# A change to a kernel

A Trainium2 kernel in raw Bass. Each change is traced through the code before it is run; then its result is given, and at the end why.

## The inputs

From the reference program:

~~~python
D_MODEL = 1024
BATCH = 1
SEQ = 256
DEPTH = 2
DEC_BATCH = 1
DEC_SEQ = 1024
PAST_LEN = 256
GRID_W = 64
EPS = 1e-6
ADA_CHUNKS = 6
DN_HEADS = 4
DN_DK = 128
DN_DV = 128
DN_CONV = 3
DN_CHUNK = 64
QK_WIDTH = DN_HEADS * DN_DK
V_WIDTH = DN_HEADS * DN_DV
POOL_WINDOWS = (2, 4, 8, 16)
POOL_GROUPS = 4
POOL_WIDTH = D_MODEL // 2
POOL_GW = POOL_WIDTH // POOL_GROUPS
OFF_Z = 2 * QK_WIDTH + V_WIDTH
OFF_AB = OFF_Z + V_WIDTH
OFF_POOL = OFF_AB + 4 * DN_HEADS
MIX0_IN = OFF_POOL + POOL_WIDTH
HY_WIDTH = D_MODEL
HY_ORDER = 2
HY_SHORT = 3
HY_EMB = 33
HY_BANDS = (HY_EMB - 1) // 2
HY_FFN = 64
HY_MAX_DECAY = math.log(1e-2) / 0.3
HY_MIN_DECAY = math.log(1e-2) / 1.5
FFN_HIDDEN = 2816
FFN_CONV = 3
kernel_name = 'hybrid_deltanet_pool_hyena_diffusion_step'
~~~

The reference program's inputs, by name, type and shape:

~~~text
x_prompt: float32 [1, 256, 1024]
x_sample: float32 [1, 1024, 1024]
state_l0_fwd: float32 [1, 4, 128, 128]
state_l0_bwd: float32 [1, 4, 128, 128]
c: float32 [1, 1024]
c_ctx: float32 [1024]
l0_ada_w: float32 [1024, 6144]
l0_ada_b: float32 [6144]
l0_norm1: float32 [1024]
l0_w_in: float32 [1024, 2576]
l0_dn_conv_w: float32 [3, 1536]
l0_dn_a_log: float32 [2, 4]
l0_dn_dt_bias: float32 [2, 4]
l0_dn_norm_w: float32 [128]
l0_pool_w: float32 [4, 128, 128]
l0_pool_scale: float32 [512]
l0_w_out: float32 [1024, 1024]
l0_norm2: float32 [1024]
l0_ffn_up: float32 [1024, 5632]
l0_ffn_conv_w: float32 [3, 3, 2816]
l0_ffn_conv_b: float32 [2816]
l0_ffn_down: float32 [2816, 1024]
l1_ada_w: float32 [1024, 6144]
l1_ada_b: float32 [6144]
l1_norm1: float32 [1024]
l1_w_in: float32 [1024, 3072]
l1_hy_short_w: float32 [3, 3072]
l1_hy_short_b: float32 [3072]
l1_hy_w1: float32 [33, 64]
l1_hy_b1: float32 [64]
l1_hy_w2: float32 [64, 64]
l1_hy_b2: float32 [64]
l1_hy_w3: float32 [64, 64]
l1_hy_b3: float32 [64]
l1_hy_w4: float32 [64, 4096]
l1_hy_freq: float32 [64]
l1_hy_bias: float32 [2, 1024]
l1_w_out: float32 [1024, 1024]
l1_norm2: float32 [1024]
l1_ffn_up: float32 [1024, 5632]
l1_ffn_conv_w: float32 [3, 3, 2816]
l1_ffn_conv_b: float32 [2816]
l1_ffn_down: float32 [2816, 1024]
final_norm: float32 [1024]
~~~

## The kernel

This version passes the check below. Parts that the changes do not touch are left out, as marked.

~~~python
import math
from contextlib import ExitStack
import concourse.bass as bass
import numpy as np
from concourse import mybir
F32 = mybir.dt.float32
F32R = mybir.dt.float32r
ALU = mybir.AluOpType
ACT = mybir.ActivationFunctionType
AX = mybir.AxisListType
P = 128
D = 1024
KD = D // P
NS, NP_ = 1024, 256
N = NS + NP_
# ... lines 16 to 21 left out
HEADS = 4
GRID_W = 64
ROWS = NS // GRID_W
# ... lines 25 to 34 left out
NCH = D // HC
# ... lines 36 to 65 left out
        for a, n, _ in GROUPS:
# ... lines 67 to 81 left out
    lo, hi = math.log(1e-2) / 1.5, math.log(1e-2) / 0.3
# ... lines 83 to 117 left out
    def __init__(self, sem, names, rounds=1, before=0):
        self.sem, self.names, self.rounds, self.before = sem, list(names), rounds, before
# ... lines 120 to 122 left out
    def at(self, step, round_=0):
        return self.before + round_ * len(self.names) + self.index[step] + 1
    def end(self):
        return self.before + self.rounds * len(self.names)
    def did(self, step, round_=0):
        self.made += 1
        assert self.before + self.made == self.at(step, round_), (self.names, step, round_, self.made)
        return self.sem, 1
def build(nc, A, OUT):
    with ExitStack() as ctx:
        def sem(name):
            return ctx.enter_context(nc.semaphore(name))
        pieces = []
        PS = ctx.enter_context(nc.psum_tensor("PS", [P, 8, 512], F32))
        PSF = PS[:, :, :].rearrange("p b n -> p (b n)")
        class Region:
            def __init__(self, a, b):
                self.a, self.b = a, b
            def take(self, *shape, dtype=F32):
                n = math.prod(shape)
                self.a = -(-self.a // 8) * 8
                assert self.a + n <= self.b, (self.a, n, self.b)
                pieces.append(nc.alloc_sbuf_tensor_at(f"piece{len(pieces)}", [P, n], dtype, offset=BASE + 4 * self.a))
                v = pieces[-1][:, :]
                self.a += n
                if len(shape) == 2:
                    v = v.rearrange("p (a b) -> p a b", b=shape[1])
                if len(shape) == 3:
                    v = v.rearrange("p (a b c) -> p a b c", b=shape[1], c=shape[2])
                return v
            def half(self, *shape):
                v = self.take(*shape, dtype=F32R)
                return v, v.bitcast(F32)
        XT_AT, HT_AT = 0, KD * N
        FIX_AT = HT_AT + 2 * KD * NH
        W_AT = FIX_AT + 1400
# ... lines 159 to 161 left out
        HH, HH32, HL = HHW[:, :, 0:N], HHW32[:, :, 0:N], HLW[:, :, 0:N]
        fix = Region(FIX_AT, W_AT)
        VC = fix.take(VTILES * P)
        ident = fix.take(P)
# ... lines 166 to 173 left out
        def psum(bank, n):
            return PSF[:, bank * 512:bank * 512 + n]
# ... lines 176 to 190 left out
            def at(self, k):
                return self.sem, self.before + 16 * k
        def ended(eng, *which):
            for s in which:
                eng.wait_ge(s.sem, s.end())
# ... lines 196 to 212 left out
        def _(sp):
            for dst, k in ((ident, 0), (ones, 1)):
                sp.dma_start(dst, A["k_squares"][:, k * P:(k + 1) * P]).then_inc(s_const, 16)
            for j, name in enumerate(("c", "c_ctx")):
                src = A[name].rearrange("a b -> (a b)") if name == "c" else A[name]
                sp.dma_start(CR[:, j, :], src.rearrange("(p k) -> p k", p=P)).then_inc(s_cond, 16)
            sp.wait_ge(ve0.sem, ve0.at("zero_rows"))
            for name, rows in VECTORS:
                src = A[name]
                src = src if len(src.shape) == 1 else (src.rearrange("a b -> (a b)") if len(src.shape) == 2 else src.rearrange("a b c -> (a b c)"))
                width = min(P, src.shape[0])
                src = src.rearrange("(r c) -> r c", c=width)
                at, done = VCOL[name], 0
# ... lines 226 to 259 left out
        def load_x(r, slots, pairs):
            XR = [r.take(D) for _ in range(slots)]
            SQX = [r.take(D) for _ in range(2)]
            s_x = [sem(f"x_landed{slots}_{i}") for i in range(slots)]
# ... lines 264 to 268 left out
            def fetch(eng, t):
                if t >= slots:
                    eng.wait_ge(pe.sem, pe.at("hi", t - slots))
                    eng.wait_ge(ac.sem, ac.at("square", t - slots))
                src = A["x_sample"][0, t * P:(t + 1) * P, :] if t < NS // P else A["x_prompt"][0, t * P - NS:(t + 1) * P - NS, :]
                eng.dma_start(XR[t % slots], src).then_inc(s_x[t % slots], 16)
            def turn(eng, t):
                eng.wait_ge(s_x[t % slots], 16 * (t // slots + 1))
                for half, who in ((0, ve), (1, ac)):
                    if t >= len(pairs):
                        eng.wait_ge(who.sem, who.at(("lo", "hi")[half], t - len(pairs)))
                    for k in range(4):
                        kk = 4 * half + k
                        m = eng.transpose(PS[:, bank(t) + half, k * P:(k + 1) * P], XR[t % slots][:, kk * P:(kk + 1) * P], ident)
                    m.then_inc(*pe.did(("lo", "hi")[half], t))
            def low_channels(eng, t):
                eng.wait_ge(pe.sem, pe.at("lo", t))
                eng.tensor_copy(XT[:, 0:4, t * P:(t + 1) * P], PS[:, bank(t), :].rearrange("p (k t) -> p k t", t=P)).then_inc(*ve.did("lo", t))
# ... lines 287 to 293 left out
                eng.wait_ge(pe.sem, pe.at("hi", t))
# ... lines 295 to 303 left out
        NA, LANES = 4, 4
# ... lines 305 to 310 left out
        def _(sp):
            for n in range(NA):
                for t in ((0, 1, 2), (3, 4, 5), (6, 7), (8, 9))[n]:
                    x_fetch(sp, t)
                src = A["l0_ada_w"].rearrange("(p k) n -> p k n", k=KD)[:, :, n * 512:(n + 1) * 512]
# ... lines 316 to 321 left out
        def _(pe):
            pe.wait_ge(ve00.sem, ve00.at("wide"))
            def rows(n):
                pe.wait_ge(s_aw[n % RAWS], 16 * (n // RAWS + 1))
                if n >= 2:
                    pe.wait_ge(veR.sem, veR.at("rows", n - 2))
# ... lines 328 to 332 left out
                pe.wait_ge(veR.sem, veR.at("rows", n))
# ... lines 334 to 346 left out
        def _(ve):
            def rows(n):
                ve.wait_ge(peA.sem, peA.at("rows", n))
                if n >= 2:
                    ve.wait_ge(peT0.sem, peT0.at("turn", n - 2))
                ve.tensor_copy(AR[n % 2], PS[:, 2 + n % 2, :]).then_inc(*veR.did("rows", n))
# ... lines 353 to 365 left out
        prev = [pe0, ve0, ve00, ac0, peA, peT0, veR, veM] + x_steps
        LO_ON_VE = (2, 5, 7)
        W_FREE = (W_AT, W_AT + 3 * N)
        def norm(prev, x_ready, squares, which, shift, early, order=range(KD)):
# ... lines 370 to 422 left out
            def _(eng):
# ... lines 424 to 428 left out
                for k in range(KD + 1):
# ... lines 430 to 435 left out
                    if k - 1 in LO_ON_VE:
                        eng.wait_ge(ac3.sem, ac3.at(f"p{k - 1}"))
                        for (a, n, j), g in zip(GROUPS, "sp"):
                            eng.scalar_tensor_tensor(HL[:, k - 1, a:a + n], T[(k - 1) % 4][:, a:a + n], shift(k - 1, j), HH32[:, k - 1, a:a + n],
                                                     ALU.add, ALU.subtract).then_inc(*ve2.did(f"lo_{g}{k - 1}"))
            @program("po")
            def _(eng):
# ... lines 443 to 448 left out
                for k in po_tiles:
                    eng.wait_ge(ac3.sem, ac3.at(f"hi{k}"))
                    eng.tensor_tensor(HL[:, k, :], T[k % 4], HH32[:, k, :], ALU.subtract).then_inc(*po.did(f"lo{k}"))
            return [pe, poS, ac, ac2, ac3, ve, ve2, po], wait_lo
        def first_norm(prev, shift, early):
# ... lines 454 to 476 left out
            def _(eng):
                ended(eng, *prev)
                eng.activation(SS, SS, ACT.Sqrt, scale=1.0 / D, bias=eps).then_inc(*ac2.did("root"))
                early["ac"](eng)
                for k in range(KD):
                    eng.wait_ge(ve2.sem, ve2.at(f"p{k}"))
                    for (a, n, j), g in zip(GROUPS, "sp"):
                        dst = (HH[:, k] if k in LO_ON_VE else T[k % 4])[:, a:a + n]
                        eng.activation(dst, T[k % 4][:, a:a + n], ACT.Identity, bias=shift(k, j)).then_inc(*ac3.did(f"{g}{k}"))
                    if k not in LO_ON_VE:
                        eng.wait_ge(ac3.sem, ac3.at(f"p{k}"))
                        eng.activation(HH[:, k, :], T[k % 4], ACT.Copy).then_inc(*ac3.did(f"hi{k}"))
            @program("ve")
            def _(eng):
                eng.wait_ge(ac2.sem, ac2.at("root"))
                ended(eng, *prev)
                eng.reciprocal(SS, SS).then_inc(*ve.did("inv"))
                eng.wait_ge(ve.sem, ve.at("inv"))
                eng.tensor_tensor(DIAG, over(ident, NT), bcast(SS, P), ALU.mult).then_inc(*ve.did("diag"))
                eng.wait_ge(pe.sem, pe.end())
                for k in range(KD + 1):
# ... lines 498 to 503 left out
                    if k - 1 in LO_ON_VE:
                        eng.wait_ge(ac3.sem, ac3.at(f"p{k - 1}"))
                        for (a, n, j), g in zip(GROUPS, "sp"):
                            eng.scalar_tensor_tensor(HL[:, k - 1, a:a + n], T[(k - 1) % 4][:, a:a + n], shift(k - 1, j), HH32[:, k - 1, a:a + n],
                                                     ALU.add, ALU.subtract).then_inc(*ve2.did(f"lo_{g}{k - 1}"))
            @program("po")
            def _(eng):
                early["po"](eng)
                for k in po_tiles:
                    eng.wait_ge(ac3.sem, ac3.at(f"hi{k}"))
# ... lines 514 to 526 stand in the diff
                pe = steps("pe_w", ["used"], count)
                ac = steps("ac_w", ["hi"], count)
                po = steps("po_w", ["lo"], count)
                def load(self, eng, i, src, shape):
# ... lines 531 to 537 stand in the diff
                    if i >= count:
                        return
# ... lines 540 to 556 stand in the diff
            xh, xl = halves_of
            for n_, (w, x) in enumerate(((wh, xh), (wh, xl), (wl, xh))):
                for b, (a, n) in enumerate(chunks):
                    m = eng.matmul(PS[:, bank + b, 0:n], w, x[:, a:a + n], start=first and n_ == 0, stop=last and n_ == 2)
            return m
        def mod(layer, part):
            return lambda k, j: MOD[:, layer, 8 * part + k, j:j + 1]
        def mixer_even(before_norm, prev, h_ready, early):
            x_r = Region(XT_AT, HT_AT)
            PO, KT = x_r.take(HEADS, N), x_r.take(HEADS, N)
            r = Region(W_AT, ARENA - 256)
            QT, VT = r.take(HEADS, N), r.take(HEADS, N)
            late_at = r.a
            late = Region(r.a, r.a + 8712)
            ring_at = Region(r.a, r.a + 6144)
            r.a += 6144
            PADN = N + 4
            PAD, CV = r.take(PADN), r.take(PADN)
# ... lines 575 to 579 left out
            OT = Region(XT_AT, HT_AT).take(HEADS, N)
            top = Region(W_AT, W_AT + 2 * HEADS * N)
            GAP = 8
            WU = GAP + NS + GAP + NP_ + GAP
            UPAD, PA, PB, INV = top.take(WU), top.take(WU), top.take(WU), top.take(N)
# ... lines 585 to 588 left out
            w_in = A["l0_w_in"].rearrange("(k p) n -> p k n", p=P)
# ... lines 590 to 597 left out
            ring = weight_ring(ring_at, n_t)
            NB, PER, ADA_TILES = 2 * (13 - NA), 3, 7
            BW = [Region(W_AT + 5248 + 2048 * i, W_AT + 5248 + 2048 * (i + 1)).take(KD, 256) for i in range(2)]
            BR = [Region(W_AT + 9344 + 256 * i, W_AT + 9344 + 256 * (i + 1)).take(256) for i in range(2)]
# ... lines 602 to 606 left out
            def fetch_half(eng, h):
                if h >= 2:
                    eng.wait_ge(peB.sem, peB.at("rows", h - 2))
                layer, m = divmod(NA + h // 2, 12)
                at = m * 512 + h % 2 * 256
                eng.dma_start(BW[h % 2], A[f"l{layer}_ada_w"].rearrange("(p k) n -> p k n", k=KD)[:, :, at:at + 256]).then_inc(s_aw[h % 2], 16)
            def half_rows(eng, h):
                eng.wait_ge(s_aw[h % 2], 16 * (h // 2 + 2))
                if h >= 2:
                    eng.wait_ge(acBr.sem, acBr.at("rows", h - 2))
# ... lines 617 to 619 left out
                m.then_inc(*peB.did("rows", h))
            def half_columns(eng, h):
                eng.wait_ge(acBr.sem, acBr.at("rows", h))
# ... lines 623 to 625 left out
                m.then_inc(*peBt.did("turn", h))
            def half_leaves(eng, h):
                eng.wait_ge(peB.sem, peB.at("rows", h))
                if h >= 2:
                    eng.wait_ge(peBt.sem, peBt.at("turn", h - 2))
                eng.activation(BR[h % 2], PS[:, 6 + h % 2, 0:256], ACT.Copy).then_inc(*acBr.did("rows", h))
            def modulation(eng):
# ... lines 633 to 641 left out
                for i in range(1, 2):
                    layer, second = divmod(i, 2)
# ... lines 644 to 646 left out
                for i in range(1, 2):
                    layer, second = divmod(i, 2)
# ... lines 649 to 780 left out
            def _(eng):
                for i, (kind, g, _) in enumerate(tiles):
# ... lines 783 to 814 left out
                    for a, n, j in GROUPS:
                        src = PSF[:, 1536 * (i % 2) + a:1536 * (i % 2) + a + n]
# ... lines 817 to 842 left out
            def _(eng):
# ... lines 844 to 846 left out
                for g, w in enumerate(WINDOWS):
                    eng.wait_ge(ac.sem, ac.at("p", g))
                    src = UPAD
                    for i in range(doubled[g]):
# ... lines 851 to 857 left out
                        src = dst
# ... lines 859 to 871 left out
                for i in range(12):
# ... lines 873 to 884 left out
                    for k in range(3):
                        wcol = vec("l0_dn_conv_w", 12 * k + pos[kind] + g)
                        src, dst = PAD[:, k:k + PADN - 2], CV[:, 1:PADN - 1]
# ... lines 888 to 907 left out
                eng.tensor_scalar(BT, BT, 1.0, None, ALU.add).then_inc(*veG.did("one"))
                eng.wait_ge(veG.sem, veG.at("one"))
# ... lines 910 to 916 left out
                eng.tensor_tensor(HL[:, 4 + g, :], PO[:, g, :], HH32[:, 4 + g, :], ALU.subtract).then_inc(*poP.did("lo", g))
# ... lines 918 to 949 left out
            def chunk(it, d):
                first, count = (0, NS // P) if it < NS // P else (NS // P, NP_ // P)
# ... lines 952 to 1055 left out
            def _(eng):
                ended(eng, *part1, *part2)
                eng.wait_ge(s_small, 64)
                for stage, d, it in SCHEDULE:
                    pe, ve, ac, po, bf, cc, c = pe_d[d], ve_d[d], ac_d[d], po_d[d], B[d], C[d], chunk(it, d)
                    v = int(stage[1:]) if stage[1:].isdigit() else 0
                    def tt(step, out, a, b, op):
# ... lines 1063 to 1215 left out
            def _(eng):
                ended(eng, *part3)
                def out_step(i, k, first, last):
                    eng.wait_ge(*((poH.sem, poH.at("lo", k)) if k < HEADS else (poP.sem, poP.at("lo", k - 4))))
# ... lines 1220 to 1238 left out
                first, last = HEADS, HEADS - 1
# ... lines 1240 to 1266 left out
            def _(eng):
# ... lines 1268 to 1276 left out
                for i in range(HEADS):
                    eng.wait_ge(veH.sem, veH.at(f"mul{i}2"))
                    eng.activation(HH[:, i, :], OT[:, i, :], ACT.Copy).then_inc(*acHi.did("hi", i))
# ... lines 1280 to 1282 left out
            def _(eng):
                ended(eng, *part3)
                eng.wait_ge(s_zb, 32)
                for i in range(HEADS):
                    eng.wait_ge(acH.sem, acH.at("sq", i))
                    eng.scalar_tensor_tensor(OT[:, i, :], OT[:, i, :], vec("l0_dn_norm_w"), ZT[:, i, :], ALU.mult, ALU.mult).then_inc(*veH.did(f"gate{i}"))
# ... lines 1289 to 1291 left out
                def diagonal(i):
                    if i >= 2:
                        eng.wait_ge(peHb.sem, peHb.at("b", 3 * (i - 2) + 2))
                    eng.tensor_tensor(DIAG[i % 2], over(ident, NT), bcast(SS[:, NT * i:NT * (i + 1)], P), ALU.mult).then_inc(*veH.did(f"diag{i}"))
# ... lines 1296 to 1309 left out
                for i, m in enumerate(OUT_ORDER):
# ... lines 1311 to 1313 left out
                    for a, n, j in GROUPS:
                        at = 1536 * (i % 2) + a
                        eng.scalar_tensor_tensor(XT[:, m, a:a + n], PSF[:, at:at + n], MOD[:, 0, 16 + m, j:j + 1],
# ... lines 1317 to 1319 left out
            def _(eng):
                ended(eng, *part3)
                ring_out.lo(eng, 1)
                for i in range(HEADS):
                    eng.wait_ge(acHi.sem, acHi.at("hi", i))
                    eng.tensor_tensor(HL[:, i, :], OT[:, i, :], HH32[:, i, :], ALU.subtract).then_inc(*poH.did("lo", i))
                for i in range(2, KD):
                    ring_out.lo(eng, i)
            part4 = [peH, peHb, acH, acHr, acHi, veH, poH]
# ... lines 1329 to 1355 stand in the diff
                    m.then_inc(*ring.pe.did("used", i))
# ... lines 1357 to 1367 stand in the diff
                ended(eng, *prev)
                eng.wait_ge(*x_back)
                for i in range(KD):
                    eng.wait_ge(ring.pe.sem, ring.pe.at("used", i))
                    for a, n, j in GROUPS:
                        at = 1536 * (i % 2) + a
                        eng.scalar_tensor_tensor(XT[:, i, a:a + n], PSF[:, at:at + n], MOD[:, layer, 16 + i, j:j + 1],
# ... lines 1375 to 1378 left out
            return x_ready, range(KD), w_free, [ring.pe, ring.ac, ring.po, ve], out_rows, ring, ve
# ... lines 1380 to 1382 left out
        def conv_glu(layer, x_in, order, w_free, prev, out_rows, ring_before, x_steps, tail=None):
            order = list(order)
            r = Region(W_AT, ARENA)
# ... lines 1386 to 1391 left out
            sq_r = Region(squares_at, r.a)
            SQ = [sq_r.take(N), sq_r.take(N)]
            DIAG = Region(squares_at + N, squares_at + 2 * N).take(NT, P)
            CV, RS = r.take(N), r.take(N)
            GRID = (ROWS + 2) * (GRID_W + 2)
            PAD = r.take(GRID + NP_ + 2)
            if layer == 0:
                QW = r.take(KD, P)
                assert r.a <= W_AT + LATE + OUT_EVEN + 1024
            r.a = W_AT + LATE + OUT_EVEN + 1024
            HI1, LO1, RAW = r.half(1024), r.half(1024), r.take(1024)
            HI0, LO0 = r.half(1024), r.half(1024)
            SSQ, BA, BG = r.take(NT), r.take(2), r.take(2)
            SQ.append(Region(HT_AT + (KD - EARLY_U) * NH, HT_AT + (KD - EARLY_U + 1) * NH).take(N))
            inner = PAD[:, 0:GRID].rearrange("p (r c) -> p r c", c=GRID_W + 2)[:, 1:ROWS + 1, 1:GRID_W + 1]
            line = PAD[:, GRID + 1:GRID + 1 + NP_]
# ... lines 1408 to 1431 left out
            veU = steps("ve_norm_u", [f"c{q}" for q in range(KD)] + [f"d{q}" for q in range(KD)] + sum([[f"s{q}", f"p{q}"] for q in range(KD)], []))
# ... lines 1433 to 1527 left out
            def shape(item):
# ... lines 1529 to 1532 left out
            def _(eng):
                ended(eng, *w_free)
                for i, (kind, j, m) in enumerate(items):
                    if kind == "d":
                        a, b = GROUPS_OF[j][0] * P, (GROUPS_OF[j][-1] + 1) * P
                        src = down[a:b, m * 2 * P:(m + 1) * 2 * P].rearrange("(k p) n -> p k n", p=P)
                    else:
                        c = (HIDDEN if kind == "g" else 0) + j * P
                        src = upv[:, :, c:c + P]
# ... lines 1542 to 1545 left out
                            eng.wait_ge(peQ.sem, peQ.at("rows", q - 1))
# ... lines 1547 to 1550 left out
            def turn(eng, q):
                eng.wait_ge(acQ.sem, acQ.at("rows", q))
                at_ = P + 2 * (q // 2)
                eng.matmul(PS[:, 6 + q % 2, at_:at_ + 2], QR[q % 2], SEL, start=True, stop=True).then_inc(*peQt.did("turn", q))
# ... lines 1555 to 1594 left out
                        eng.wait_ge(po.sem, po.at("lo", tiles[-1]))
# ... lines 1596 to 1615 left out
                        eng.wait_ge(peQ.sem, peQ.at("rows", q))
                        if q >= 2:
                            eng.wait_ge(peQt.sem, peQt.at("turn", q - 2))
# ... lines 1619 to 1646 left out
                        eng.wait_ge(ac.sem, ac.at("hi", j))
                        (_, hh), (hl, _) = HIDS[j % SLOTS]
                        eng.tensor_tensor(hl, CV, hh, ALU.subtract).then_inc(*po.did("lo", j))
            @program("ve")
            def _(eng):
                ended(eng, *prev)
                eng.memset(PAD, 0.0).then_inc(*veZ.did("pad"))
                for i, (kind, j, mp) in enumerate(items):
# ... lines 1655 to 1669 left out
                    if kind == "a":
# ... lines 1671 to 1675 left out
                            eng.wait_ge(po.sem, po.at("lo", j - 1))
# ... lines 1677 to 1679 left out
                        for k in range(9):
                            w = vec(w_name, k * KH + j)
                            src = grid[:, k // 3:k // 3 + ROWS, k % 3:k % 3 + GRID_W]
# ... lines 1683 to 1687 left out
                        for k in range(3):
                            w = vec(w_name, (3 + k) * KH + j)
                            src, dst = PAD[:, GRID + k:GRID + k + NP_], CV[:, NS:N]
# ... lines 1691 to 1721 left out
        JOBS = [(c, order) for c in range(NCH) for order in range(2)]
# ... lines 1723 to 1749 left out
        N_TREE = 20
# ... lines 1751 to 1760 left out
        N_FOLD = 14
# ... lines 1762 to 1813 left out
        def mixer_hyena(before_norm, prev, h_ready, early):
# ... lines 1815 to 1825 left out
            HD = r.take(NPOS)
            PADN = N + 4
            ring_from = r.a
            ring_at, r.a = Region(r.a, r.a + 5 * 1024), r.a + 5 * 1024
            PAD, CV = r.take(PADN), [r.take(PADN) for _ in range(2)]
            STG = r.take(NT, P)
            m_r = Region(XT_AT, HT_AT)
            FEAT, ARG, TMP, RED, MLPW = m_r.take(NPOS), m_r.take(512), m_r.take(512), [m_r.take(512) for _ in range(2)], m_r.take(3, FFN64)
            n_t, nj = 6 * NCH, len(JOBS)
# ... lines 1835 to 1837 left out
            filt_dram = {"s": nc.dram_tensor("filters_s", (len(JOBS), P, 17, HC), F32, kind="Internal").ap(),
                         "p": nc.dram_tensor("filters_p", (len(JOBS), P, 5, HC), F32, kind="Internal").ap()}
            s_x, s_mlp, s_k, s_c = sem("x_spilled"), sem("mlp_landed"), sem("hyena_tables_landed"), sem("hyena_chunk_landed")
# ... lines 1841 to 1843 left out
            ALL_LEAVES = [(g, l) for g in "sp" for l in range(len(LEAVES[g]) + 1)]
# ... lines 1845 to 1878 left out
            place = {(id(st), step, rnd): q for q, (st, step, rnd) in enumerate(small)}
# ... lines 1880 to 1886 left out
            def leaf_slot(f, g, l):
                count = f * len(ALL_LEAVES) + ALL_LEAVES.index((g, l))
# ... lines 1889 to 1895 left out
            def _(eng):
# ... lines 1897 to 1911 left out
                for n in range(n_t + 1):
# ... lines 1913 to 1917 left out
                    if n in LEAF_AT:
                        f = LEAF_AT[n]
                        for q, (g, l) in enumerate(ALL_LEAVES):
# ... lines 1921 to 1924 left out
                            rows = 1 if last else 2
# ... lines 1926 to 1944 left out
            def _(eng):
                def mlp(f, c):
# ... lines 1947 to 1949 left out
                    src = FEAT if f == 0 else HD
# ... lines 1951 to 1983 left out
                def turn(n):
                    eng.wait_ge(veW.sem, veW.at("c2", n))
                    for tt in range(NT):
                        at = 1 + tt * P + (2 if tt >= NS // P else 0)
                        m = eng.transpose(PS[:, 3 * (n % 2) + tt // 4, (tt % 4) * P:(tt % 4 + 1) * P], CV[n % 2][:, at:at + P], ident)
                    m.then_inc(*peT.did("t", n))
# ... lines 1990 to 2025 left out
            def _(eng):
# ... lines 2027 to 2034 left out
                def leaf(f, g, l):
# ... lines 2036 to 2039 left out
                    buf, stored, count = leaf_slot(f, g, l)
# ... lines 2041 to 2089 left out
            def _(eng):
# ... lines 2091 to 2101 left out
                    eng.tensor_scalar(TMP[half], ARG[half], 1 / (2 * math.pi), MAGIC, ALU.mult, ALU.add).then_inc(*ve.did("turns", i))
                    eng.wait_ge(ve.sem, ve.at("turns", i))
                    eng.tensor_scalar(TMP[half], TMP[half], MAGIC, None, ALU.subtract).then_inc(*ve.did("whole", i))
                    eng.wait_ge(ve.sem, ve.at("whole", i))
                    eng.scalar_tensor_tensor(ARG[half], TMP[half], -TWO_PI_HI, ARG[half], ALU.mult, ALU.add).then_inc(*ve.did("hi", i))
                    eng.wait_ge(ve.sem, ve.at("hi", i))
                    if i >= 2:
                        eng.wait_ge(acM.sem, acM.at("sin", i - 2))
                    eng.scalar_tensor_tensor(red[half], TMP[half], -TWO_PI_LO, ARG[half], ALU.mult, ALU.add).then_inc(*ve.did("lo", i))
                    eng.wait_ge(ve.sem, ve.at("lo", i))
# ... lines 2112 to 2128 left out
                for n in range(n_t + 1):
# ... lines 2130 to 2136 left out
                    if n < n_t:
# ... lines 2138 to 2141 left out
                        for k in range(3):
                            wcol = vec("l1_hy_short_w", 24 * k + col)
                            src, dst = PAD[:, k:k + PADN - 2], CV[n % 2][:, 1:PADN - 1]
# ... lines 2145 to 2171 left out
            Z, X = [z_0, mid.take(NT, HC)], mid.take(NT, HC)
            QUEUE = [(c + i, order) for c in range(0, NCH, 2) for order in range(2) for i in range(2)]
            assert len(QUEUE) == nj
            XB = [X] * (nj - 1) + [Z[0]]
            turns = [k for k, (c, order) in enumerate(QUEUE) if order]
# ... lines 2177 to 2181 left out
            peZ, peI, acC, veC, veU, smC = {}, {}, {}, {}, {}, {}
            veT0 = steps("ve_conv_first_tree", [f"zt{i}" for i in range(N_TREE)])
            veT = steps("ve_conv_tree", [f"zt{i}" for i in range(N_FOLD)], nj - 1)
            acZ = steps("ac_conv_turned", sum([[f"n{l + 1}", f"w{l}"] for l, _, _ in PAIRS], []), nj - 1)
            ORDER = {"s": (2, 3, 4, 5, 6, 7, 0, 1), "p": (0, 1)}
            BACK = [("s", 2), ("s", 3), ("p", 0), ("p", 1)] + [("s", l) for l in ORDER["s"][2:]]
# ... lines 2188 to 2197 left out
            peO, acO, veO = steps("pe_turn", ["t0", "t1"], NCH), steps("ac_turn", ["hi0", "hi1"], NCH), steps("ve_turn", ["lo0", "lo1"], NCH)
# ... lines 2199 to 2208 left out
            def wait_conv_bank(eng, g, k, kind, l):
                item = ORDER[g].index(l) + (len(ORDER[g]) if kind == "i" else 0) - N_BANKS[g]
                if item >= len(ORDER[g]):
                    eng.wait_ge(acC[g].sem, acC[g].at(f"i{ORDER[g][item - len(ORDER[g])]}", k))
                elif item >= 0:
                    eng.wait_ge(veC[g].sem, veC[g].at(taken(g, ORDER[g][item]), k))
                elif k:
                    before = [l_ for l_ in ORDER[g] if bank_of(g, "i", l_) == bank_of(g, kind, l)][-1]
                    eng.wait_ge(acC[g].sem, acC[g].at(f"i{before}", k - 1))
            def first_loads(eng):
# ... lines 2219 to 2226 left out
                for i, stored in enumerate(s_leaf):
                    eng.wait_ge(stored, 16 * len(range(i, nj * len(ALL_LEAVES), len(LEAF))))
# ... lines 2229 to 2242 left out
            def leaf_forward(eng, g, l, k):
                wait_conv_bank(eng, g, k, "z", l)
                if g == "s":
                    K, T = KB2[k % 2]["s"], TB2[k % 2]["s"]
                    rhs = [[T[:, 2 * l + u, :] for u in range(2)]]
                    if k == 0:
                        eng.wait_ge(veT0.sem, veT0.at(leaf_step[l]))
                    elif l < 2:
                        eng.wait_ge(veT.sem, veT.at(f"zt{2 + l}", k - 1))
# ... lines 2252 to 2255 left out
                else:
                    rhs = [[Z[k % 2][:, NS // P + u, :] for u in range(2)]]
                transform(eng, bank_of(g, "z", l), matrices(FW, l, False), *rhs).then_inc(*peZ[g].did(f"z{l}", k))
            def scaled(eng, k):
                T = TB2[k % 2]["s"]
                for l, th, made in PAIRS:
                    eng.wait_ge(veT.sem, veT.at(f"zt{made}", k - 1))
                    eng.activation(row(T, 2 * l + 2, 2), row(T, 2 * l, 2), ACT.Copy, scale=-math.sin(th)).then_inc(*acZ.did(f"n{l + 1}", k - 1))
                    eng.wait_ge(acZ.sem, acZ.at(f"n{l + 1}", k - 1))
                    eng.activation(row(T, 2 * l, 2), row(T, 2 * l, 2), ACT.Copy, scale=math.sin(th)).then_inc(*acZ.did(f"w{l}", k - 1))
            def start_tree(eng, k):
                c, order = QUEUE[k]
# ... lines 2268 to 2272 left out
                if k == 1:
                    ended(eng, ring.pe)
                eng.wait_ge(s_z[k % 2], 16 * (c // 2 + 1))
                if k >= 2:
                    for g in "ps":
                        eng.wait_ge(veU[g].sem, veU[g].at("gate", k - 2))
                if k:
# ... lines 2280 to 2285 stand in the diff
                eng.wait_ge(s_tok, 16 * n_t)
                eng.dma_start(IV.rearrange("p a b -> p (a b)"), A["k_inv8"]).then_inc(s_iv, 16)
                eng.dma_start(Z[1], tok_dram[0, 1]).then_inc(s_z[1], 16)
                eng.dma_start(X, tok_dram[1, 0]).then_inc(s_xg, 16)
                for k, (c, order) in enumerate(QUEUE):
                    if k + 1 < nj:
                        for g in "ps":
                            eng.wait_ge(veC[g].sem, veC[g].at(taken(g, last_leaf(g)), k))
                            eng.dma_start(HB[g], filt_dram[g][JOBS.index(QUEUE[k + 1])]).then_inc(s_h[g], 16)
                    if order and c + 2 < NCH:
                        eng.wait_ge(*tree_made(k))
                        eng.wait_ge(peZ["p"].sem, peZ["p"].at("z1", k))
                        eng.dma_start(Z[k % 2], tok_dram[0, c + 2]).then_inc(s_z[k % 2], 16)
                    if k + 1 == nj - 1:
                        eng.wait_ge(*tree_made(k))
                        eng.wait_ge(peZ["p"].sem, peZ["p"].at("z1", k))
                        eng.dma_start(XB[k + 1], tok_dram[2, QUEUE[k + 1][0]]).then_inc(s_xl, 16)
                        for g in "ps":
                            eng.wait_ge(veU[g].sem, veU[g].at("gate", k))
                        eng.dma_start(XT, spill).then_inc(s_x, 16)
                    elif k + 1 < nj:
                        if order:
                            eng.wait_ge(peO.sem, peO.at("t1", c))
                        else:
                            for g in "ps":
                                eng.wait_ge(veU[g].sem, veU[g].at("gate", k))
                        eng.dma_start(X, tok_dram[1 + QUEUE[k + 1][1], QUEUE[k + 1][0]]).then_inc(s_xg, 16)
            @program("pe")
            def _(eng):
                def inverse(g, l, k):
                    K = KB2[k % 2][g]
                    wait_conv_bank(eng, g, k, "i", l)
                    eng.wait_ge(smC[g].sem, smC[g].at(f"im{l - l % 2}", k))
                    transform(eng, bank_of(g, "i", l), matrices(IV, l, True), [K[:, 2 * l, :], K[:, 2 * l + 1, :]]).then_inc(*peI[g].did(f"i{l}", k))
                def turn(k):
                    c = QUEUE[k][0]
# ... lines 2322 to 2329 stand in the diff
                for k, (c, order) in enumerate(QUEUE):
                    if k == 0:
                        eng.wait_ge(acT.sem, acT.end())
                        rest = ORDER["s"][3:]
                    else:
                        eng.wait_ge(s_z[k % 2], 16 * (c // 2 + 1))
                        if order:
                            eng.wait_ge(veU["p"].sem, veU["p"].at("gate", k - 2))
# ... lines 2338 to 2340 left out
                    for l in rest:
                        if k - 2 in turns and l in (ORDER["s"][0], ORDER["s"][3]):
                            eng.wait_ge(veO.sem, veO.at(f"lo{ORDER['s'].index(l) // 3}", QUEUE[k - 2][0]))
                        leaf_forward(eng, "s", l, k)
                    if k == 0:
                        eng.wait_ge(s_iv, 16)
                    for g, l in BACK:
                        inverse(g, l, k)
# ... lines 2349 to 2374 stand in the diff
            def _(eng):
                for rnd in range(nj):
                    for g, a in BACK[::2]:
                        kr, ki, tr, ti = quarters(KB2[rnd % 2][g], TB2[rnd % 2][g], a)
# ... lines 2379 to 2384 stand in the diff
                    ve, K, T, H = veC[g], KB2[rnd % 2][g], TB2[rnd % 2][g], HB[g]
                    eng.wait_ge(s_h[g], 16 * (rnd + 1))
                    for l, n in batches:
                        bank = bank_of(g, "z", l)
                        both = PS[:, bank:bank + n, :].rearrange("p n (u c) -> p n u c", u=2)
                        keep, other = (b[:, 2 * l:2 * (l + n), :].rearrange("p (n u) c -> p n u c", u=2) for b in (K, T))
                        if l == 0:
                            near = ends(H, 2 * len(LEAVES[g]))
                        else:
                            near = H[:, 2 * l:2 * (l + n), :].rearrange("p (n u) c -> p n u c", u=2)[:, :, 0:1, :].to_broadcast([P, n, 2, HC])
                        cross = H[:, 2 * l:2 * (l + n), :].rearrange("p (n u) c -> p n u c", u=2)[:, :, 1:2, :].to_broadcast([P, n, 2, HC])
                        eng.wait_ge(peZ[g].sem, peZ[g].at(f"z{l + n - 1}", rnd))
                        eng.tensor_tensor(keep, both, near, ALU.mult).then_inc(*ve.did(f"near{l}", rnd))
                        eng.tensor_tensor(other, both, cross, ALU.mult).then_inc(*ve.did(f"cross{l}", rnd))
                def spread(k):
# ... lines 2400 to 2406 stand in the diff
                    eng.wait_ge(veU[g].sem, veU[g].at(last, k))
                    eng.wait_ge(*((s_xg, 16 * (k + 1)) if k < nj - 1 else (s_xl, 16)))
                    f, n = FIRST[g], T_OF[g]
                    eng.scalar_tensor_tensor(row(dst, f, n), row(TB2[k % 2][g], 0, n), scale, row(XB[k], f, n), ALU.mult, ALU.mult).then_inc(*veU[g].did("gate", k))
                for k in range(nj):
                    eng.wait_ge(*tree_made(k))
# ... lines 2413 to 2415 left out
                    if k + 1 < nj:
                        start_tree(eng, k + 1)
                    if k - 1 in turns and k < nj - 1:
                        spread(k - 1)
                    K, T, TP_ = KB2[k % 2]["s"], TB2[k % 2]["s"], TB2[k % 2]["p"]
                    eng.wait_ge(acC["p"].sem, acC["p"].at(f"i{last_leaf('p')}", k))
                    eng.tensor_tensor(row(TP_, 0, 2), row(TP_, 0, 2), row(TP_, 2, 2), ALU.add).then_inc(*veU["p"].did("it0", k))
                    gate("p", k, "it0", 4.0)
                    eng.wait_ge(acC["s"].sem, acC["s"].at(f"i{last_leaf('s')}", k))
                    untree(eng, veU["s"], "it", k, K, T)
                    gate("s", k, f"it{N_INV - 1}", 1.0)
# ... lines 2427 to 2433 stand in the diff
        before, early = prev, {}
        prev, h_ready = norm(prev, x_ready, W_FREE, 2, mod(1, 0), early)
        class FinalRows:
            def __init__(self):
                h, hl = Region(HT_AT, HT_AT + 5 * NH), Region(HT_AT + KD * NH, HT_AT + (KD + 5) * NH)
                self.SQ = [h.take(N) for _ in range(5)] + [hl.take(N) for _ in range(KD - 5)]
# ... lines 2440 to 2452 left out
        x_ready, prev = conv_glu(1, *mixer_hyena(before, prev, h_ready, early), tail=final_rows)
        def store(prev, x_ready):
            r = Region(W_AT, ARENA)
# ... lines 2456 to 2468 left out
            def sums(eng, b):
                for tt in range(*PARTS[b]):
                    m = eng.matmul(PS[:, SUMS + b, tt:tt + 1], SQ[0][:, tt * P:(tt + 1) * P], ones[:, 0:1], start=True, stop=True)
                m.then_inc(*pen.did(f"sum{b}"))
            def turn(eng, t, half):
                for k in range(4):
                    m = eng.transpose(PS[:, pairs[t % EARLY] + half, k * P:(k + 1) * P], XT[:, 4 * half + k, t * P:(t + 1) * P], ident)
                m.then_inc(*pe.did(("lo", "hi")[half], t))
# ... lines 2477 to 2491 left out
                        eng.wait_ge(who.sem, who.at(("lo", "hi")[half], t - EARLY))
# ... lines 2493 to 2506 left out
                    eng.wait_ge(pe.sem, pe.at("lo", t))
                    eng.tensor_scalar(OR[t][:, 0:512], PS[:, pairs[t % EARLY], :], RS[:, t:t + 1], None, ALU.mult).then_inc(*ve.did("lo", t))
# ... lines 2509 to 2520 left out
                    eng.wait_ge(pe.sem, pe.at("hi", t))
# ... lines 2522 to 2529 left out
                    eng.wait_ge(ve.sem, ve.at("lo", t))
                    eng.wait_ge(ac.sem, ac.at("hi", t))
# ... lines 2532 to 2557 left out
def kernel(**inputs):
# ... lines 2559 to 2561 left out
    arrays, A, OUT = {}, {}, {}
    for name, a in {**inputs, **constants()}.items():
        a = np.ascontiguousarray(a)
        arrays[f"in_{name}"] = a
        A[name] = nc.dram_tensor(f"in_{name}", a.shape, mybir.dt.from_np(a.dtype), kind="ExternalInput").ap()
    for name, shape in _OUTS.items():
        OUT[name] = nc.dram_tensor(f"out_{name}", shape, F32, kind="ExternalOutput").ap()
# ... lines 2569 to 2571 left out
~~~

## The check

Each version is built for the chip and then run in the instruction-level simulator with its race detector on. The run must end, and the outputs must be finite and agree with the reference within bounds. A version can fail by a data race, a semaphore race, a deadlock, NaN or inf, wrong values, a read of memory that it has not written, or a refusal by the build. The simulator fills memory that was never written with NaN and refuses most reads of bytes that still belong to an earlier tile.

## Change 1, to the kernel above

~~~diff
--- before.py
+++ after.py
@@ -514,13 +514,13 @@
                     eng.tensor_tensor(HL[:, k, :], T[k % 4], HH32[:, k, :], ALU.subtract).then_inc(*po.did(f"lo{k}"))
             return [pe, ac2, ac3, ve, ve2, po], wait_lo
         LATE = 8 * N
-        OUT_ODD, OUT_EVEN = 24, 4032
+        OUT_ODD, OUT_EVEN = 168, 4032
         class Rows:
             def __init__(self):
                 self.pe = steps("pe_out_rows", [f"row{k}" for k in range(6)])
                 self.after_tile = lambda eng, i: None
         spill = nc.dram_tensor("x_spill", (P, KD, N), F32, kind="Internal").ap()
-        def weight_ring(region, count, raws=2, slots=None, name="w"):
+        def weight_ring(region, count, raws=2, slots=None, name="w", first=None):
             RAW, HI, LO = slots or ([region.take(1024) for _ in range(raws)], [region.half(1024) for _ in range(2)], [region.half(1024) for _ in range(2)])
             class Ring:
                 landed = [Landing(f"{name}_landed{i}", len(range(i, count, raws))) for i in range(raws)]
@@ -531,7 +531,9 @@
                     if i >= raws:
                         eng.wait_ge(self.po.sem, self.po.at("lo", i - raws))
                         eng.wait_ge(self.ac.sem, self.ac.at("hi", i - raws))
-                    eng.dma_start(self.view(RAW[i % raws], shape), src).then_inc(self.landed[i % raws].sem, 16)
+                    eng.dma_start(self.view(self.slots(i)[0], shape), src).then_inc(self.landed[i % raws].sem, 16)
+                def slots(self, i):
+                    return first if first and i == 0 else (RAW[i % raws], HI[i % 2], LO[i % 2])
                 def view(self, slot, shape):
                     return slot[:, 0:shape[0] * shape[1]].rearrange("p (a b) -> p a b", b=shape[1])
                 def hi(self, eng, i, n=1024):
@@ -540,17 +542,19 @@
                     eng.wait_ge(*self.landed[i % raws].at(i // raws + 1))
                     if i >= 2:
                         eng.wait_ge(self.pe.sem, self.pe.at("used", i - 2))
-                    eng.activation(HI[i % 2][0][:, 0:n], RAW[i % raws][:, 0:n], ACT.Copy).then_inc(*self.ac.did("hi", i))
+                    raw, hi, _ = self.slots(i)
+                    eng.activation(hi[0][:, 0:n], raw[:, 0:n], ACT.Copy).then_inc(*self.ac.did("hi", i))
                 def lo(self, eng, i, n=1024):
                     if i >= count:
                         return
                     eng.wait_ge(self.ac.sem, self.ac.at("hi", i))
-                    eng.tensor_tensor(LO[i % 2][0][:, 0:n], RAW[i % raws][:, 0:n], HI[i % 2][1][:, 0:n], ALU.subtract)\
-                        .then_inc(*self.po.did("lo", i))
+                    raw, hi, lo = self.slots(i)
+                    eng.tensor_tensor(lo[0][:, 0:n], raw[:, 0:n], hi[1][:, 0:n], ALU.subtract).then_inc(*self.po.did("lo", i))
                 def ready(self, eng, i):
                     eng.wait_ge(self.po.sem, self.po.at("lo", i))
                 def get(self, i, shape):
-                    return self.view(HI[i % 2][0], shape), self.view(LO[i % 2][0], shape)
+                    _, hi, lo = self.slots(i)
+                    return self.view(hi[0], shape), self.view(lo[0], shape)
             return Ring()
         def product(eng, bank, weights, halves_of, first, last, chunks=CHUNKS):
             wh, wl = weights
@@ -1329,27 +1333,35 @@
             def x_ready(eng, k):
                 eng.wait_ge(veP.sem, veP.at("p", OUT_ORDER.index(k)))
             return x_ready, OUT_ORDER, part3 + part4, part4 + [ring_out.pe, ring_out.ac, ring_out.po, veP], out_rows, ring_out, veP
-        def project(weight, w_free, prev, layer, x_back):
+        def out_ring(first_at):
             even, odd = Region(W_AT + LATE + OUT_EVEN, ARENA), Region(W_AT + LATE + OUT_ODD, W_AT + LATE + OUT_EVEN)
             raws, his, los = [r.take(1024) for r in (even, odd)], [r.half(1024) for r in (even, odd)], [r.half(1024) for r in (even, odd)]
-            ring = weight_ring(None, KD, 2, (raws, his, los))
+            return weight_ring(None, KD, 2, (raws, his, los), first=(first_at.take(1024), first_at.half(1024), first_at.half(1024)))
+        def project(ring, weight, first_free, ring_free, w_free, prev, layer, x_back, row_wait, last_turns):
             ve = steps("ve_proj", ["s", "p"], KD)
             out_rows = Rows()
             wv = weight.rearrange("(k p) n -> p k n", p=P)
             @program("sp")
             def _(eng):
-                ended(eng, *w_free)
+                ended(eng, *first_free)
                 for i in range(KD):
+                    if i == 1:
+                        ended(eng, *ring_free)
                     ring.load(eng, i, wv[:, :, i * P:(i + 1) * P], (KD, P))
             @program("pe")
             def _(eng):
-                ended(eng, *prev)
                 for i in range(KD):
                     ring.ready(eng, i)
                     if i >= 2:
                         eng.wait_ge(ve.sem, ve.at("p", i - 2))
                     wh, wl = ring.get(i, (KD, P))
+                    if i == 1:
+                        ended(eng, *prev)
                     for k in range(KD):
+                        if i == 0:
+                            if k == KD // 2:
+                                last_turns(eng)
+                            row_wait(eng, k)
                         m = product(eng, 3 * (i % 2), (wh[:, k, :], wl[:, k, :]), (HH[:, k], HL[:, k]), k == 0, k == KD - 1)
                         if i == KD - 1 and k < 6:
                             m.then_inc(*out_rows.pe.did(f"row{k}"))
@@ -1357,11 +1369,12 @@
             @program("ac")
             def _(eng):
                 ended(eng, *w_free)
-                for i in range(KD):
+                for i in range(2, KD):
                     ring.hi(eng, i)
             @program("po")
             def _(eng):
-                for i in range(KD):
+                ended(eng, *prev)
+                for i in range(1, KD):
                     ring.lo(eng, i)
             @program("ve")
             def _(eng):
@@ -2280,6 +2293,14 @@
                     fold_tree(eng, veT, "zt", k - 1, Z[k % 2], KB2[k % 2]["s"], TB2[k % 2]["s"])
                 else:
                     tree(eng, veT0, "zt", 0, Z[0], 0, Z[0], 0, KB2[0]["s"], TB2[0]["s"])
+            w_ring = out_ring(Region(W_AT + 3200, W_AT + 7552))
+            LATE_TURNS = (nj - 2, nj - 1)
+            def pieces(k, half):
+                c = QUEUE[k][0]
+                if k not in LATE_TURNS:
+                    return [(lambda rows: rows[:, 2 * c + half, 0:N], psum(3 * half, N))]
+                sample = [(lambda rows: rows[:, 2 * c + half, 0:NS], psum(3 + 3 * half, NS))]
+                return sample if half else sample + [(lambda rows: rows[:, 2 * c:2 * c + 2, NS:N], psum(5, 512).rearrange("p (a b) -> p a b", b=NP_))]
             @program("sp")
             def _(eng):
                 ended(eng, *part1)
@@ -2322,8 +2343,6 @@
                     for g in "ps":
                         eng.wait_ge(veU[g].sem, veU[g].at("gate", k))
                     for half in range(2):
-                        if k == turns[-1]:
-                            eng.wait_ge(veO.sem, veO.at(f"lo{half}", c - 1))
                         for tt in range(NT):
                             m = eng.transpose(PS[:, 3 * half + tt // 4, (tt % 4) * P:(tt % 4 + 1) * P], XB[k][:, tt, half * P:(half + 1) * P], ident)
                         m.then_inc(*peO.did(f"t{half}", c))
@@ -2349,26 +2368,51 @@
                     if k - 1 in turns and k < nj - 1:
                         eng.wait_ge(acC["s"].sem, acC["s"].at(f"i{last_leaf('s')}", k))
                         turn(k - 1)
-                eng.wait_ge(acC["s"].sem, acC["s"].end())
                 for g in "ps":
-                    eng.wait_ge(veU[g].sem, veU[g].end())
-                turn(nj - 2)
-                turn(nj - 1)
+                    eng.wait_ge(acC[g].sem, acC[g].end())
+            def last_turns(eng):
+                for k in LATE_TURNS:
+                    c = QUEUE[k][0]
+                    for g in "ps":
+                        eng.wait_ge(veU[g].sem, veU[g].at("gate", k))
+                    def one(at, tt, half):
+                        return eng.transpose(PSF[:, at:at + P], XB[k][:, tt, half * P:(half + 1) * P], ident)
+                    for half in range(2):
+                        if k == nj - 1:
+                            eng.wait_ge(veO.sem, veO.at(f"lo{half}", c - 1))
+                        if half == 0:
+                            for tt in range(NS // P):
+                                one(1536 + tt * P, tt, half)
+                            if k == nj - 1:
+                                eng.wait_ge(veO.sem, veO.at("lo1", c - 1))
+                            for q in range(4):
+                                m = one(5 * 512 + q * P, NS // P + q % 2, q // 2)
+                        else:
+                            for tt in range(NS // P):
+                                m = one(3072 + tt * P, tt, half)
+                        m.then_inc(*peO.did(f"t{half}", c))
             @program("ac")
             def _(eng):
                 def spread(k):
                     c = QUEUE[k][0]
                     for half in range(2):
                         eng.wait_ge(peO.sem, peO.at(f"t{half}", c))
-                        eng.activation(HH[:, 2 * c + half, :], psum(3 * half, N), ACT.Copy).then_inc(*acO.did(f"hi{half}", c))
+                        for place, src in pieces(k, half):
+                            m = eng.activation(place(HH), src, ACT.Copy)
+                        m.then_inc(*acO.did(f"hi{half}", c))
                 for k, (c, order) in enumerate(QUEUE):
                     for g, l in BACK:
                         eng.wait_ge(peI[g].sem, peI[g].at(f"i{l}", k))
                         eng.activation(row(TB2[k % 2][g], 2 * l, 2), PS[:, bank_of(g, "i", l), :], ACT.Copy).then_inc(*acC[g].did(f"i{l}", k))
+                        if k == nj - 1 and (g, l) == BACK[4]:
+                            w_ring.hi(eng, 0)
                     if k + 1 < nj:
                         scaled(eng, k + 1)
                     if k - 1 in turns and k < nj - 1:
                         spread(k - 1)
+                w_ring.hi(eng, 1)
+                for g in "ps":
+                    eng.wait_ge(veU[g].sem, veU[g].end())
                 spread(nj - 2)
                 spread(nj - 1)
             @program("po")
@@ -2379,6 +2423,7 @@
                         eng.wait_ge(veC[g].sem, veC[g].at(taken(g, a + 1), rnd))
                         eng.tensor_tensor(kr, kr, ti, ALU.subtract).then_inc(*smC[g].did(f"re{a}", rnd))
                         eng.tensor_tensor(ki, ki, tr, ALU.add).then_inc(*smC[g].did(f"im{a}", rnd))
+                w_ring.lo(eng, 0)
             @program("ve")
             def _(eng):
                 def multiply(g, rnd, batches):
@@ -2400,7 +2445,9 @@
                     c = QUEUE[k][0]
                     for half in range(2):
                         eng.wait_ge(acO.sem, acO.at(f"hi{half}", c))
-                        eng.tensor_tensor(HL[:, 2 * c + half, :], psum(3 * half, N), HH32[:, 2 * c + half, :], ALU.subtract).then_inc(*veO.did(f"lo{half}", c))
+                        for place, src in pieces(k, half):
+                            m = eng.tensor_tensor(place(HL), src, place(HH32), ALU.subtract)
+                        m.then_inc(*veO.did(f"lo{half}", c))
                 def gate(g, k, last, scale):
                     order = QUEUE[k][1]
                     dst = XB[k] if order else Z[k % 2]
@@ -2427,7 +2474,10 @@
                 spread(nj - 2)
                 spread(nj - 1)
             done = [peO, acO, veO, veT0, veT, acZ] + [x[g] for x in (peZ, peI, acC, veC, smC, veU) for g in "sp"]
-            return project(A["l1_w_out"], done, done, 1, (s_x, 32))
+            ring_free = [veT0, veT] + [x[g] for x in (peZ, peI, veC) for g in "sp"]
+            def row_wait(eng, k):
+                eng.wait_ge(veO.sem, veO.at(f"lo{k % 2}", k // 2))
+            return project(w_ring, A["l1_w_out"], [veC["s"]], ring_free, done, done, 1, (s_x, 32), row_wait, last_turns)
         before, early = prev, {}
         prev, h_ready = first_norm(prev, mod(0, 0), early)
         x_ready, prev = conv_glu(0, *mixer_even(before, prev, h_ready, early))
~~~

### Trace

1. Hunks in order.
   - `OUT_ODD` goes from 24 to 168, so the odd output slot moves up 144 words. `weight_ring` gains `first`.
   - `load`, `hi`, `lo` and `get` go through `slots(i)`; tile 0 may use its own raw/hi/lo triple.
   - `project` is split. `out_ring` builds the ring; the new arguments are `ring`, `first_free`, `ring_free`, `row_wait` and `last_turns`. `ended(prev)` on pe moves to `i == 1`; ac starts at tile 2 and po at tile 1.
   - `w_ring` takes its first slot from W_AT+3200..7552. `pieces` gives the PSUM sources of the late spreads.
   - `turn` loses its `veO` wait. pe ends with `acC` waits, and the two late turns move to `last_turns` (banks 3 to 7).
   - ac gets `hi(0)`, `hi(1)` and a `veU` wait; po gets `lo(0)`. Both spreads loop over `pieces`.
   - The call passes `[veC["s"]]` and `ring_free`.

2. Space. The odd region is `Region(W_AT + LATE + OUT_ODD, W_AT + LATE + OUT_EVEN)`: 4032 - 168 = 3864 words. Three takes of 1024 need 3072, plus at most 7 words of alignment. It fits. The first slot has 4352 words and also needs 3072. No total grows beyond these bounds.

3. Whose bytes are W_AT+3200..7552? `filt_dram["s"]` has shape 17 by HC per partition. Each chunk has two halves of P, so HC = 256 and 17 * 256 = 4352, exactly the region's length. That matches `HB["s"]`, although the allocation itself is left out. Its last reader is `multiply("s")` at round 7, which counts on `veC["s"]`. Its last DMA writer is awaited by `s_h[g]` in that multiply. sp runs `ended(eng, *first_free)` before load 0, so the load follows both. `hi(0)` waits for the landing and `lo(0)` waits for `hi(0)`, so the other two parts are ordered through it.

4. Step order in the ring. ac calls `hi` for 0, 1 (hyena program), then 2..7; po calls `lo` for 0, then 1..7. The `did` assertion holds. `slots(0)` returns `first`; `slots(1)` returns the odd triple; `slots(2)` returns the even triple. Tile 2 waits for `lo(0)` and `hi(0)` in `load`, and for `used(0)` in `hi`, which is more than it needs.

5. Does `hi(0)` deadlock, sitting after BACK[4] = ("s", 4) at k = 7? It needs load 0. sp first finishes its loop: the last blocking trip is k = 6, waiting for `veU` gate 6, which needs only `acC` of round 6. It then needs the end of `veC["s"]`, which needs the z transforms of round 7. Those are issued by `leaf_forward` over `rest`, ahead of the `inverse` loop on pe. `wait_conv_bank` for z asks for `veC` of this round or `acC` of round 6. No edge returns to ac after BACK[4]. The cycle does not exist, given that the multiplies stand before the printed `acC` waits on ve (the call lines are left out).

6. `hi(1)`: load 1 waits for the ends of `veT0`, `veT`, `peZ`, `peI` and `veC`. The last `peI` needs ac to empty banks of round 7, which ac has done before it reaches `hi(1)`. After `hi(1)` ac waits for the end of `veU`, whose last gate needs only `acC`. That closes.

7. Is the odd or even slot still live when load 1 passes `ring_free` rather than all of `done`? The buffers alive after that point are X (`XB[6]`), Z[0] (`XB[7]`), and the K/T buffers read by `untree` and `gate`. The FW/IV tables, HB and Z[1] end with the five listed groups: the last Z[1] readers are the fold for k = 7 (`veT`) and `leaf_forward` on "p" (`peZ`). The addresses of X, Z[0] and K/T are left out, so disjointness cannot be proved. The 144-word shift fits a neighbour ending at the new start, but no printed line states it.

8. Turn schedule. nj = 8 and QUEUE is (0,0),(1,0),(0,1),(1,1),(2,0),(3,0),(2,1),(3,1); `turns` = [2,3,6,7]. The condition `k - 1 in turns and k < nj - 1` runs turns 2 and 3 inside the loop; 6 and 7 are LATE_TURNS with c = 2, 3. `peO` counts c = 0,1,2,3 in order. The removed wait in `turn` applied only to k = 7, now handled in `last_turns`.

9. pe in `project`, i = 0. `ready(0)` needs `lo(0)`, which precedes po's `ended(prev)`. For k = 0..3 `row_wait` asks for `veO` lo0/lo1 of c = 0, 1, made inside the loop. At k = 4 `last_turns` runs, and `row_wait(4)` asks for lo0 of c = 2. For k = 7 it is lo1 of c = 3. `veO` follows `acO`, so HH and HL are both written before their matmuls. ac and ve reach their late spreads without needing a project step from pe other than `last_turns`. No cycle.

10. PSUM banks. Product i = 0 accumulates in banks 0, 1, 2. Late transposes write 1536..2560 (banks 3, 4), 2560..3072 (bank 5) and 3072..4096 (banks 6, 7). The Trainium skill's PSUM page clears written bits per bank and quadrant, so the open groups in 0 to 2 are untouched. Before the product, pe waits for `acC` end on both groups; every inverse waited for `smC`, which waited for `veC`, so older readers of these banks are done. Spreads of chunks 0 and 1 were awaited at rounds 4 and 5 by `veO` lo0 and lo1. ac and ve read banks 3 to 7 while pe writes 0 to 2: different banks.

11. Late turn 7 against spread 6. Half 0 waits lo0 of c = 2, whose increment stands on the last piece, the bank 5 read. Banks 3, 4 and 5 are free. It then also waits for lo1 before bank 5, which frees 6 and 7. lo1 of c = 2 needs t1 of c = 2, issued earlier on pe. Product i = 1 in banks 3 to 5 comes after `ended(prev)`, which includes `veO`.

12. Values. q = 0..3 puts tile 8 + q % 2 of half q // 2 at bank 5, offset 128q. `pieces` reads 512 words as [2, 256] into rows 2c and 2c+1, columns 1024..1280. Row a is half a, so the layout agrees. The sample halves come from `psum(3, 1024)` and `psum(6, 1024)`. All are ScalarE or VectorE reads of PSUM with SBUF outputs, legal for those engines.

13. Only the last of two spread instructions increments. Can the waiter overtake the first? The Trainium skill's PSUM page calls the ScalarE and VectorE queues strict FIFO, and the increment fires at completion of the later instruction. The two write disjoint columns, so neither reads the other's result.

14. Does conv_glu reuse the first slot too early? Its PAD memset follows `ended(eng, *prev)`, which includes `ring.pe`. `x_ready` passes through `ve_proj`, which follows `used(0)`, the last read of the first slot. sp waits only for `w_free`; its raw slot RAW is at W_AT+17344, past the even triple. Some other buffers are on left-out lines.

15. No fault follows from a printed line. The riskiest new access is load 0 over `HB["s"]`, closed by `ended(eng, *first_free)`. Remaining doubt lies in the early load of the odd slot, with addresses unseen. The forecast is a pass.

Verdict before the run: it passes the check (chance of passing: 75 in 100).

### Result

The version passed the check. It also gave the right result on a Trainium2 chip.

## Why change 1 passed

A near version failed with a data race:

~~~text
PsumBankConflict: PSUM bank conflict (core 0): DVE READ(PS) and the earlier Activation READ(PS) both use PSUM bank 5, partitions 0-31, and nothing orders them: the earlier instruction is Activation instruction #1358 and engine DVE is only synchronized with Activation instructions through #1356.
Prior Instruction I-31247 : ACT Activation out=[dt.float32r@piece1_50_set+7444:[[10272, 128], [1, 256]]] in=[dt.float32@PS_set+2816:[[4096, 128], [1, 256]], 0, 1, 0] func=ActivationFunctionType.Copy  update:S[ac_turn]++1
[cut]
~~~

From that version to this one:

~~~diff
--- before.py
+++ after.py
@@ -2297,7 +2297,9 @@
             LATE_TURNS = (nj - 2, nj - 1)
             def pieces(k, half):
+                c = QUEUE[k][0]
                 if k not in LATE_TURNS:
-                    return [(0, N, psum(3 * half, N))]
-                return [(0, NS, psum(3 + 3 * half, NS)), (NS, NP_, PSF[:, 5 * 512 + half * NP_:5 * 512 + (half + 1) * NP_])]
+                    return [(lambda rows: rows[:, 2 * c + half, 0:N], psum(3 * half, N))]
+                sample = [(lambda rows: rows[:, 2 * c + half, 0:NS], psum(3 + 3 * half, NS))]
+                return sample if half else sample + [(lambda rows: rows[:, 2 * c:2 * c + 2, NS:N], psum(5, 512).rearrange("p (a b) -> p a b", b=NP_))]
             @program("sp")
             def _(eng):
@@ -2396,6 +2398,6 @@
                     for half in range(2):
                         eng.wait_ge(peO.sem, peO.at(f"t{half}", c))
-                        for a, n, src in pieces(k, half):
-                            m = eng.activation(HH[:, 2 * c + half, a:a + n], src, ACT.Copy)
+                        for place, src in pieces(k, half):
+                            m = eng.activation(place(HH), src, ACT.Copy)
                         m.then_inc(*acO.did(f"hi{half}", c))
                 for k, (c, order) in enumerate(QUEUE):
@@ -2444,6 +2446,6 @@
                     for half in range(2):
                         eng.wait_ge(acO.sem, acO.at(f"hi{half}", c))
-                        for a, n, src in pieces(k, half):
-                            m = eng.tensor_tensor(HL[:, 2 * c + half, a:a + n], src, HH32[:, 2 * c + half, a:a + n], ALU.subtract)
+                        for place, src in pieces(k, half):
+                            m = eng.tensor_tensor(place(HL), src, place(HH32), ALU.subtract)
                         m.then_inc(*veO.did(f"lo{half}", c))
                 def gate(g, k, last, scale):
~~~

The place where it could most easily have broken is bank 5 in the two late spreads. There ScalarE and VectorE both read the prompt columns, and after `hi0` ScalarE does not wait for VectorE.

In the near version each half copied its own 256 words of bank 5. ScalarE, after `hi0`, went on to half 1 and read `PS_set+2816`, which is 5 * 512 + 256. VectorE, released by `hi0`, could meanwhile read bank 5 for half 0. The message says this: VectorE is synchronized only through #1356 and the ScalarE read is #1358. The output offset 7444 is 5 * 1284 + 1024, taking 10272 / 8 = 1284 as the row pitch. That is row 5, so c = 2, half 1. That #1356 carried `hi0` is likely.

Now `return sample if half else sample + [...]` makes half 0 read all 512 words into rows 2c and 2c + 1. ScalarE's only bank 5 read of the chunk then precedes `hi0`, and VectorE reads it after `acO.at(f"hi{half}", c)`. In half 1 ScalarE reads banks 6 and 7 while VectorE may read 3 to 5. For the next chunk, `veO.at("lo1", c - 1)` precedes the new bank 5 transposes.

The message gives the rule, and the Trainium skill's PSUM page agrees: reads of one bank and quadrant by two engines collide.

The trace in hindsight. The forecast was right, but no step tested ScalarE's PSUM reads against VectorE's. Step 10 compared both only with TensorE, step 11 looked only at the rewriting of banks, and step 12 only at the layout and at which engines may read PSUM.

Step 5, "needs only `acC` of round 6", is false: gate 6 also waits for `s_xg` at 16 * 7 = 112. Step 6, "whose last gate needs only `acC`", is false: gate 7 also waits for `(s_xl, 16)`. `sp` issues the `s_xg` DMA before it waits for gate 6 and the `s_xl` DMA before load 0, so neither makes a cycle.

Steps 3, 5, 7 and 14 lean partly on left-out lines: the address of `HB`, the multiply calls, the live buffers' addresses, and the projection's `x_ready`. Step 13 infers completion order from the FIFO rule. The pass settles step 7's odd slot for the simulator; the chip run showed right values.

To carry over. When a split PSUM evacuation is read by ScalarE and then VectorE, list the banks each reads after every semaphore step. Two halves sharing a bank and quadrant need the two engines' reads of it ordered, because unordered reads against reads collide there.
